# A change to a kernel

A Trainium2 kernel in raw Bass. Each change is traced through the code before it is run; then its result is given, and at the end why.

## The inputs

From the reference program:

~~~python
D_MODEL = 1024
BATCH = 1
SEQ = 256
DEPTH = 1
HEAD_DIM = 64
DIL_GROUPS = ((128, 1), (512, 4), (2048, 16))
A_HEADS_PER_GROUP = 4
A_HEADS = A_HEADS_PER_GROUP * len(DIL_GROUPS)
A_OUT = A_HEADS_PER_GROUP * HEAD_DIM
B_HEADS = 4
B_V_DIM = 2 * HEAD_DIM
B_OUT = B_HEADS * B_V_DIM
C_HEADS = 4
C_OUT = C_HEADS * HEAD_DIM
IDX_HEADS = 8
IDX_DIM = 64
TOPK_MAX = 256
D_FF = 2816
NUM_BUCKETS = 32
MAX_DISTANCE = 2048
BIAS_HEADS = A_HEADS + B_HEADS + C_HEADS
Q_BLOCK = 128
RMS_EPS = 1e-6
A_QKV_COLS = 3 * A_HEADS * HEAD_DIM
B_QK_COLS = 4 * B_HEADS * HEAD_DIM
B_V_COLS = B_HEADS * B_V_DIM
C_COLS = C_HEADS * HEAD_DIM + 2 * HEAD_DIM
IDX_COLS = IDX_HEADS * IDX_DIM + IDX_DIM + IDX_HEADS
GATE_COLS = 3 * D_MODEL
N_IN = A_QKV_COLS + B_QK_COLS + B_V_COLS + C_COLS + IDX_COLS + GATE_COLS
CTX_LEN = 256
GRID_W = 64
HY_WIDTH = 512
HY_BANDS = 16
HY_EMB = 2 * HY_BANDS + 1
HY_FILTER_ORDER = 64
HY_DECAY_TARGET = 1e-2
HY_DECAY_SHORT = 0.3
HY_DECAY_LONG = 1.5
def setup_inputs(seed=0):
    out = dict(first_inputs(seed))
    for name, value in second_inputs(seed + 1).items():
        if name != "x":
            out[name + "_2"] = value
    return out
def setup_inputs(seed=0):
    import zlib
    import numpy as np
    out = dict(_drawn_inputs(seed))
    spreads = {}
    factors = {'diff_lambda': 3.464,
     'hy_conv_b_2': 3.187,
     'hy_ffn_b1_2': 4.201,
     'hy_ffn_b2_2': 2.736,
     'hy_freq_2': 7.518,
     'rw_ln_b_2': 7.163}
    for name, (base, spread) in spreads.items():
        noise = np.random.default_rng([zlib.crc32(name.encode()), seed]).standard_normal(out[name].shape)
        drawn = base * np.exp(spread * noise) if base else spread * noise
        out[name] = jnp.asarray(drawn.astype(out[name].dtype))
    for name, factor in factors.items():
        out[name] = (out[name] * factor).astype(out[name].dtype)
    return out
~~~

## The kernel

This version passes the check below. Parts that the changes do not touch are left out, as marked.

~~~python
import math
from contextlib import ExitStack
import concourse.bass as bass
import numpy as np
from concourse import mybir
P = 128
T = 256
TT = T // P
D = 1024
KC = D // P
D_FF = 2816
FC = D_FF // P
HD = 64
# ... lines 14 to 25 left out
RW_WIDTH = 512
# ... lines 27 to 41 left out
        self.src, self.first = [], {}
    def mark(self, name):
        self.first[name] = len(self.src)
# ... lines 45 to 78 left out
class Chain:
    def __init__(self, eng, sem):
        self.eng, self.sem, self.n = eng, sem, 0
    def __call__(self, ins):
        self.n += 1
        ins.then_inc(self.sem, 1)
        self.eng.wait_ge(self.sem, self.n)
    def add(self, ins):
        self.n += 1
        ins.then_inc(self.sem, 1)
    def sync(self):
        self.eng.wait_ge(self.sem, self.n)
# ... lines 91 to 141 left out
    xn, ss, ps = g.xn, g.ss, g.ps
# ... lines 143 to 181 left out
        self.nc, self.g, self.S, self.src, self.xn, self.j = nc, g, S, src, xn, j
# ... lines 183 to 201 left out
        t, half = q // 2, q % 2
# ... lines 203 to 207 left out
        t, half = q // 2, q % 2
# ... lines 209 to 227 left out
    order = [(0, 0), (1, 0), (0, 1), (1, 1)]
    def __init__(self, nc, g, S, src, gain, pair, first):
        self.nc, self.g, self.S, self.src, self.gain, self.pair, self.first = nc, g, S, src, gain, pair, first
    def quarter(self, q, k):
        t, half = self.order[q]
# ... lines 233 to 236 left out
        for q, (t, half) in enumerate(self.order):
# ... lines 238 to 244 left out
        nc, g, S = self.nc, self.g, self.S
# ... lines 246 to 258 left out
        nc, g, S = self.nc, self.g, self.S
# ... lines 260 to 271 left out
def setup_phase(nc, g, I):
    with ExitStack() as ctx:
        S = Sems(nc, ctx, "setup")
        rows = ctx.enter_context(nc.sbuf_tensor("vec_rows", [P, 2, P], F32))
        buckets = ctx.enter_context(nc.sbuf_tensor("buckets", [NUM_BUCKETS, BIAS_HEADS + DIST], F32))
        dmask = ctx.enter_context(nc.sbuf_tensor("dist_mask", [BIAS_HEADS, DIST], F32))
        wide = ctx.enter_context(nc.sbuf_tensor("wide_rows", [12, T], F32))
        dbias = g.dist_bias
        lamv = ctx.enter_context(nc.sbuf_tensor("lam_rows", [P, 4 * HD + 8], F32))
# ... lines 281 to 327 left out
            nc.tensor.transpose(g.ps[:, 1, 0:NB], rows[0:NB, 1, :], g.ident[0:NB, 0:NB]).then_inc(S["cols"], 1)
# ... lines 329 to 352 left out
        S = Sems(nc, ctx, name)
# ... lines 354 to 359 left out
        xt, ps = g.xt2, g.ps
        first = g.stream.first[name]
# ... lines 362 to 365 left out
        tiles = list(range(first, down0 + pairs))
# ... lines 367 to 496 left out
        self.nc, self.g, self.S, self.pr, self.parts, self.i0, self.n = nc, g, S, pr, parts, i0, n
# ... lines 498 to 538 left out
QT_CHUNKS = ([(A_COL + P * i, "qk_gain", 0 if i < 6 else 1) for i in range(12)]
# ... lines 540 to 543 left out
def mixer_phase(nc, g):
    with ExitStack() as ctx:
        S = Sems(nc, ctx, "mix")
        def sb(name, shape):
            return ctx.enter_context(nc.sbuf_tensor(name, shape, F32))
        pr = sb("proj", [P, TT, N_IN])
        ps = g.ps
# ... lines 551 to 553 left out
        with ExitStack() as inner:
# ... lines 555 to 574 left out
            def _(act):
                entry.act(act)
                act.wait_ge(S1["rstd"], 1)
                def copy(k):
                    wait_used(g, act, in0 + k)
                    dst, src = copy_out(k)
                    for t in range(TT):
                        ins = nc.scalar.activation(dst[:, t], src[:, t], ACT.Copy, scale=g.ss[:, 6 + t:7 + t])
                    ins.then_inc(S1["copied"], 1)
# ... lines 584 to 591 left out
def mixer_attention(nc, g, pr, gate0, n_gates):
    with ExitStack() as ctx:
        S = Sems(nc, ctx, "att")
        def sb(name, shape):
            return ctx.enter_context(nc.sbuf_tensor(name, shape, F32))
        ps = g.ps
        qt = sb("qt", [P, len(QT_CHUNKS), T])
        hs = sb("head_sums", [P, TT, 48])
        parts = [ctx.enter_context(nc.sbuf_tensor(f"gate_{part}", [P, 2, WT // 4], F32R)) for part in ("whi", "wlo")]
        gates = Gates(nc, g, S, pr, parts, gate0, n_gates)
        with ExitStack() as inner:
# ... lines 603 to 618 left out
            order = plain + [i for i in range(len(QT_CHUNKS)) if i not in plain]
# ... lines 620 to 686 left out
                    nc.vector.tensor_copy(bias_pairs[:, n], ps[:, 4 + n % 3, :]).then_inc(S1["flipped"], 1)
# ... lines 688 to 736 left out
        S = Sems(nc, ctx, "idx")
        def sb(name, shape):
            return ctx.enter_context(nc.sbuf_tensor(name, shape, F32))
        relu = sb("relu", [P, 2, 2, T])
        wix = sb("wix", [P, TT, IDX_HEADS])
        ps = g.ps
# ... lines 743 to 800 left out
        ch(nc.vector.match_replace(out=wk, in_to_replace=top[:], in_values=src, imm_value=-3e38))
# ... lines 802 to 816 left out
def softmax_units(nc, g, pr, qt, score, keep, gates):
    with ExitStack() as ctx:
        S = Sems(nc, ctx, "sm")
        def sb(name, shape):
            return ctx.enter_context(nc.sbuf_tensor(name, shape, F32))
# ... lines 822 to 825 left out
        ps, o = g.ps, g.o
# ... lines 827 to 860 left out
        def _(pe):
# ... lines 862 to 886 left out
            def outputs(i):
# ... lines 888 to 891 left out
                for j in range(n_turn[u]):
                    for kt in range(t + 1):
# ... lines 894 to 898 left out
                        first = n == 0 if joint else kt == 0
# ... lines 900 to 1034 left out
def column_product(nc, g, pe, i, bank, entry=None):
# ... lines 1036 to 1051 left out
def turn_rows(nc, g, pe, S, src, dst_name, n, bank0=0):
    q = 0
    for t in range(TT):
        for half in range(n // 4):
# ... lines 1056 to 1062 left out
def turned_place(g, dst, q, n, bank0=0):
    t, half = q // (n // 4), q % (n // 4)
    return (dst[:, 4 * half:4 * half + 4, P * t:P * t + P],
            g.ps[:, bank0 + q % 2, :].rearrange("p (k n) -> p k n", k=4))
def turned_hi(nc, g, act, S, pair, dst_name, n, bank0=0):
# ... lines 1068 to 1070 left out
def turned_lo(nc, g, dve, S, pair, dst_name, n, bank0=0):
# ... lines 1072 to 1078 left out
        S = Sems(nc, ctx, "mo")
        def sb(name, shape):
            return ctx.enter_context(nc.sbuf_tensor(name, shape, F32))
        ps, o = g.ps, g.o
# ... lines 1083 to 1261 left out
def token_product(nc, g, pe, lhs, i0, n_tiles, k0=0):
# ... lines 1263 to 1279 left out
    def sb(name, shape):
        return ctx.enter_context(nc.sbuf_tensor(name, shape, F32))
    g.ps = ctx.enter_context(nc.psum_tensor("ps", [P, 8, 512], F32))
# ... lines 1283 to 1288 left out
    g.scale, g.shift = sb("scale", [P, 3, KC]), sb("shift", [P, 3, KC])
# ... lines 1290 to 1309 left out
def first_block(nc, g, I, ctx, dump=None):
    with ExitStack() as mine:
        def sb(name, shape):
            return mine.enter_context(nc.sbuf_tensor(name, shape, F32))
# ... lines 1314 to 1344 left out
CH = 32
NCH = T // CH
PAIRS = 4
# ... lines 1348 to 1369 left out
class Modulation:
# ... lines 1371 to 1373 left out
        def sb(nm, shape, scope=ctx):
            return scope.enter_context(nc.sbuf_tensor(f"{name}_{nm}", shape, F32))
        self.nc, self.g, self.I, self.S, self.ps = nc, g, I, S, g.ps
        n, self.of, self.step_of = 0, {}, {}
# ... lines 1378 to 1382 left out
        self.csil, self.rows = sb("csil", [P, KC, 32]), sb("mod_rows", [P, 2, 256])
# ... lines 1384 to 1391 left out
        self.sums = self.inorm[0:96].rearrange("r (j p) -> r j p", j=4)
# ... lines 1393 to 1398 left out
        I, S = self.I, self.S
# ... lines 1400 to 1420 left out
        S = self.S
# ... lines 1422 to 1437 left out
        S = self.S
# ... lines 1439 to 1441 left out
    def pe(self, pe, k):
        S, ps, mm_, fz = self.S, self.ps, self.nc.tensor.matmul, self.fz
# ... lines 1444 to 1545 left out
        S, nc, g = self.S, self.nc, self.g
# ... lines 1547 to 1550 left out
        S, nc = self.S, self.nc
# ... lines 1552 to 1570 left out
    def pool(self, pool):
        S, tt = self.S, self.nc.gpsimd.tensor_tensor
        ch = Chain(pool, S["pool"])
# ... lines 1574 to 1581 left out
        S, g, ps, v, arg, k2 = self.S, self.g, self.ps, self.nc.vector, self.arg, self.k2
# ... lines 1583 to 1616 left out
        S, g, v = self.S, self.g, self.nc.vector
# ... lines 1618 to 1637 left out
def feature_product(g, nc, pe, S, i0, n_chunks, x, banks=4, after={}):
# ... lines 1639 to 1658 left out
def mix_neighbours(v, ch, dst, src, own, prev, nxt, add=None):
# ... lines 1660 to 1669 left out
class UnitKeys:
    def __init__(self, nc, g, I, S, sb, keys, banks, squares=None):
        self.nc, self.g, self.I, self.S, self.keys, self.banks = nc, g, I, S, keys, banks
        self.squares, self.norm = squares or sb("key_squares", [P, PAIRS, T]), sb("key_norm", [RW_HEADS, 2, T])
        self.sum, self.back = sb("head_sum", [P, PAIRS * RW_HEADS]), sb("head_back", [RW_HEADS, RW_WIDTH])
    def load(self, sp):
        sp.dma_start(self.sum[:], self.I["k_headsum"]).then_inc(self.S["key_consts"], 16)
# ... lines 1677 to 1713 left out
def context_phase(nc, g, I, z):
    with ExitStack() as ctx:
        S = Sems(nc, ctx, "ctx")
        def sb(name, shape):
            return ctx.enter_context(nc.sbuf_tensor(name, shape, F32))
        raw, table = sb("ctx_raw", [P, 9, T]), sb("ctx_table", [P, 1])
# ... lines 1720 to 1723 left out
        tiles = range(i0, i0 + 5)
# ... lines 1725 to 1740 left out
        def _(act):
# ... lines 1742 to 1744 left out
            def copy_out(k):
                for n in range(2 * k, min(2 * k + 2, 9)):
                    wait_feature(g, act, S, i0, n, 8)
                    nc.scalar.copy(raw[:, n, :], g.ps[:, n % 4, 0:T]).then_inc(S["fcopied"], 1)
# ... lines 1749 to 1786 left out
def project_phase(nc, g, I, z, zh, yh):
    with ExitStack() as ctx:
        S = Sems(nc, ctx, "proj2")
        def sb(name, shape):
            return ctx.enter_context(nc.sbuf_tensor("pj_" + name, shape, F32))
        raw = sb("raw", [P, 4, T])
# ... lines 1793 to 1796 left out
        ps, hs = g.ps, g.hs
        i0 = g.stream.first["w_in_2"]
        nf, banks = HYC + RWC, 3
        tiles = range(i0, i0 + nf // 2)
# ... lines 1801 to 1811 left out
        def _(pe):
            mm_ = nc.tensor.matmul
# ... lines 1814 to 1853 left out
        def _(act):
            def copy_out(k):
                for n in (2 * k, 2 * k + 1):
# ... lines 1857 to 1859 left out
                    nc.scalar.copy(raw[:, n % 4, :], ps[:, n % banks, 0:T]).then_inc(S["fcopied"], 1)
                if k == 5:
                    act.wait_ge(S["zturn"], 1)
                    for t in range(TT):
                        nc.scalar.copy(zt[:, t], ps[:, 4 + t, :]).then_inc(S["zt"], 1)
# ... lines 1865 to 1874 left out
        def _(dve):
# ... lines 1876 to 1888 left out
            def multiply(h):
                cols = slice(T * h, T * h + T)
# ... lines 1891 to 1897 left out
                v.tensor_tensor(ys[:, 2:4, cols], ys[:, 2:4, cols], cross[:, 2:4], ALU.add).then_inc(S["ys"], 1)
# ... lines 1899 to 1925 left out
def recurrence_phase(nc, g, I, z, store, ctx_only, name):
    with ExitStack() as ctx:
        def sb(n, shape):
            return ctx.enter_context(nc.sbuf_tensor(f"{name}_{n}", shape, F32))
        ar, bk = sb("ar", [P, PAIRS, 2, T]), sb("bk", [P, PAIRS, 2, T])
        tok = sb("tok", [P, 3, TT, RW_WIDTH])
        pc = sb("pc", [P, PAIRS, NCH])
        part = {"tm": sb("tm", [P, NCH, PAIRS, HD]), "rm": sb("rm", [P, NCH, PAIRS, HD])}
        if not ctx_only:
            part |= {"g1": sb("g1", [P, PAIRS, T]), "g2": sb("g2", [P, TT, RW_HEADS, P])}
# ... lines 1936 to 1940 left out
def recurrence_inputs(nc, g, I, z, ar, bk, tok, pc, store, part, st, ctx_only, name, d):
    with ExitStack() as ctx:
        S = Sems(nc, ctx, name + "i")
        def sb(nm, shape):
            return ctx.enter_context(nc.sbuf_tensor(f"{name}i_{nm}", shape, F32))
# ... lines 1946 to 1949 left out
        ps, kk = g.ps, g.kk
        turn0 = 2 if d else 6
        before = States(nc, g, S, store, part, st, ctx_only, 0) if d else None
# ... lines 1953 to 1960 left out
        first, last = (CH - 1, 0) if d else (0, CH - 1)
# ... lines 1962 to 1992 left out
        def _(act):
# ... lines 1994 to 2003 left out
            nc.scalar.activation(grown[:], cum[:], ACT.Exp, scale=DECAY).then_inc(S["exp"], 1)
            nc.scalar.activation(shrunk[:], cum[:], ACT.Exp, scale=-DECAY).then_inc(S["exp"], 1)
            nc.scalar.activation(pc[:], chunked(cum[:])[:, :, :, last], ACT.Exp, scale=DECAY).then_inc(S["exp"], 1)
            q = 0
            for j in range(d, 4):
                for t in range(TT):
                    act.wait_ge(S["tokturn"], q + 1)
                    dst = store["v"][:, t, :] if j == 0 else tok[:, j - 1, t, :]
                    nc.scalar.copy(dst, ps[:, turn0 + q % 2, :]).then_inc(S["tokcopy"], 1)
# ... lines 2013 to 2032 left out
        def _(dve):
# ... lines 2034 to 2057 left out
            ch.add(v.tensor_copy(chunked(ar[:, :, 0, :])[:, :, :, first], chunked(kk[:])[:, :, :, first]))
            v.tensor_tensor(chunked(ar[:, :, 0, :])[:, :, :, later], chunked(kk[:])[:, :, :, later],
                            chunked(grown[:])[:, :, :, sooner], ALU.mult).then_inc(S["ready"], 1)
            move_state()
            dve.wait_ge(S["exp"], 2)
            ch.sync()
            v.tensor_tensor(bk[:, :, 0, :], rated[:], shrunk[:], ALU.mult).then_inc(S["bk"], 1)
            move_state()
            dve.wait_ge(S["keys"], 1)
            ch(v.tensor_tensor(bk[:, :, 1, :], keys[:], shrunk[:], ALU.mult))
            move_state()
            dve.wait_ge(S["exp"], 3)
            dve.wait_ge(S["ready"], 2)
            v.tensor_tensor(chunked(ebk[:, 1]), chunked(bk[:, :, 1, :]), pc[:].unsqueeze(3).to_broadcast([P, PAIRS, NCH, CH]),
                            ALU.mult).then_inc(S["ready"], 1)
            if not ctx_only:
                ch(v.tensor_tensor(ar[:, :, 1, :], r, grown[:], ALU.mult))
            if d and not ctx_only:
# ... lines 2076 to 2082 stand in the diff
            return ctx.enter_context(nc.sbuf_tensor(f"{name}c_{nm}", shape, F32))
        S = Sems(nc, ctx, name + "c")
        ps, v = g.ps, nc.vector
# ... lines 2086 to 2130 stand in the diff
            def by_chunks(out, hs, left, right):
# ... lines 2132 to 2146 stand in the diff
                                for e in range(2):
# ... lines 2148 to 2154 stand in the diff
                                        mm = mm_(out[:, 64:96], bb[:, 0], a[:, 0], start=True, stop=True)
                                    elif kind == 1:
                                        mm = mm_(out[:, 64:128], bb[:, 0], a[:, 0:2], start=True, stop=True)
# ... lines 2158 to 2352 stand in the diff
        self.nc, self.g, self.S, self.store, self.part, self.st, self.ctx_only, self.d = nc, g, S, store, part, st, ctx_only, d
        self.moves = NCH if ctx_only else NCH - 1
    def chunk(self, n):
        return NCH - 1 - n if self.d else n
    def pe_step(self, pe, n):
        nc, S, st, ps, part = self.nc, self.S, self.st, self.g.ps, self.part
        k = self.chunk(n)
        pe.wait_ge(S["state"], n + 1)
        if n < self.moves:
            for pr in range(PAIRS):
                for par in range(2):
                    lo = HD * par
                    o0 = 256 * (n % 2) + pr * HD
                    mm = nc.tensor.matmul(ps[lo:lo + HD, 6, o0:o0 + HD], part["tm"][lo:lo + HD, k, pr],
                                          st[lo:lo + HD, n, pr], start=True, stop=True)
            mm.then_inc(S["moved"], 1)
        if self.ctx_only:
# ... lines 2370 to 2372 left out
        for par in range(2):
            h = 2 * pr_of + par
            nc.tensor.matmul(ps[:, par, 256 * of_t + HD * pr_of:256 * of_t + HD * pr_of + HD], part["g2"][:, of_t, 4 * (pr_of // 2) + 2 * par + pr_of % 2],
                             self.store["v"][:, of_t, HD * h:HD * h + HD], start=n == 0, stop=False, skip_group_check=True)
        for pr in range(PAIRS):
            for par in range(2):
                lo = HD * par
                mm = nc.tensor.matmul(ps[CH * c:CH * c + CH, par, 256 * t + HD * pr:256 * t + HD * pr + HD],
                                      part["g1"][lo:lo + HD, pr, CH * k:CH * k + CH], st[lo:lo + HD, n, pr],
# ... lines 2382 to 2389 left out
    def dve_step(self, dve, n):
        dve.wait_ge(self.S["moved"], n + 1)
        dst = self.store["carry"][:, self.d] if n == NCH - 1 else self.st[:, n + 1]
        o0 = 256 * (n % 2)
        self.nc.vector.tensor_tensor(dst, self.g.ps[:, 6, o0:o0 + 256].rearrange("p (c e) -> p c e", e=HD),
                                     self.part["rm"][:, self.chunk(n)], ALU.add).then_inc(self.S["state"], 1)
# ... lines 2396 to 2407 left out
        S = Sems(nc, ctx, name + "s")
# ... lines 2409 to 2433 left out
def merge_phase(nc, g, I, z, yh, store):
    with ExitStack() as ctx:
        S = Sems(nc, ctx, "mg")
        def sb(name, shape):
            return ctx.enter_context(nc.sbuf_tensor("mg_" + name, shape, F32))
# ... lines 2439 to 2448 left out
        ps, v = g.ps, nc.vector
# ... lines 2450 to 2476 left out
        def _(pe):
            mm_ = nc.tensor.matmul
# ... lines 2479 to 2528 left out
        def _(act):
# ... lines 2530 to 2542 left out
            nc.scalar.copy(g.xt2[0][:, 0:4], yh[:]).then_inc(S["yh_hi"], 1)
# ... lines 2544 to 2546 left out
            for t in range(TT):
                nc.scalar.copy(*branch_rows(0, t)).then_inc(S["yt_hi"], 1)
            split_hi(nc, g, act, out0 + 1)
            def hi(q):
                act.wait_ge(S["mt_turned"], q + 1)
                nc.scalar.copy(*turned_mixed(0, q)).then_inc(S["mt_hi"], 1)
# ... lines 2553 to 2657 left out
def router_phase(nc, g, I, xet, mt, aff):
    with ExitStack() as ctx:
        S = Sems(nc, ctx, "rt")
        def sb(name, shape):
            return ctx.enter_context(nc.sbuf_tensor("rt_" + name, shape, F32))
        rw, iota = sb("w", [P, KC, NE]), g.iota
        st, at = sb("st", [P, TT, 4]), sb("at", [NE, T])
# ... lines 2665 to 2669 left out
        ps, v = g.ps, nc.vector
        gain, shift = g.scale[:, 2, :], g.shift[:, 2, :]
        zero = g.xquarter[:].rearrange("p a n -> p (a n)")
# ... lines 2673 to 2681 left out
        def _(pe):
# ... lines 2683 to 2702 left out
            pe.wait_ge(S["slots"], 1)
# ... lines 2704 to 2717 left out
        def _(act):
            act.wait_ge(S["turned"], 1)
            for k in range(4, 8):
                ins = nc.scalar.activation(xt[:, k], ps[:, k // 2, T * (k % 2):T * (k % 2) + T], ACT.Identity,
                                           scale=gain[:, k:k + 1], bias=shift[:, k:k + 1])
# ... lines 2723 to 2728 left out
            for t in range(TT):
                nc.scalar.copy(xn_hi[:, t], g.xn[:, t]).then_inc(S["xn_hi"], 1)
        @block.gpsimd
        def _(pool):
            nc.gpsimd.memset(zero, 0.0).then_inc(S["zeroed"], 1)
# ... lines 2734 to 2738 left out
        def _(dve):
# ... lines 2740 to 2753 left out
            v.tensor_tensor(aff[:], aff[:], st[:, :, 3:4].to_broadcast([P, TT, NE]), ALU.mult).then_inc(S["aff"], 1)
# ... lines 2755 to 2758 left out
            v.tensor_tensor(sel[:, 0], sel[:, 0], sel[:, 2], ALU.mult).then_inc(S["slots"], 1)
# ... lines 2760 to 2762 left out
            for t in range(TT):
                v.tensor_tensor(pick[:, t], mt[:, t].unsqueeze(2).to_broadcast([P, NE, CAP]),
                                iota[:].unsqueeze(1).to_broadcast([P, NE, CAP]), ALU.is_equal).then_inc(S["pick"], 1)
# ... lines 2766 to 2769 left out
def expert_phase(nc, g, I, xet, mt, aff, out_dram):
    with ExitStack() as ctx:
        S = Sems(nc, ctx, "ex")
        def sb(name, shape):
            return ctx.enter_context(nc.sbuf_tensor("ex_" + name, shape, F32))
# ... lines 2775 to 2781 left out
        ps, v = g.ps, nc.vector
# ... lines 2783 to 2788 left out
        def _(sp):
            for n in range(EX_LATE, NE * TPE, 2):
# ... lines 2791 to 2793 left out
                if n == ER:
                    sp.dma_start(post[:], g.post_dram[0:1, 1].to_broadcast([P, D])).then_inc(S["post"], 16)
# ... lines 2796 to 2800 left out
        def _(pe):
            mm_ = nc.tensor.matmul
            def expert(e):
# ... lines 2804 to 2819 left out
                for c in range(4):
                    cols = hid[:].rearrange("s (p h) -> s h p", h=4)[:, c, :]
# ... lines 2822 to 2861 left out
        def _(dve):
# ... lines 2863 to 2883 left out
            for t in range(TT):
# ... lines 2885 to 2888 left out
                bank = ps[:, 2 * t:2 * t + 2, :].rearrange("p b n -> p (b n)")
                ch(v.scalar_tensor_tensor(tmp[:, t], bank, ss[:, 4 + t:5 + t], post[:], ALU.mult, ALU.mult))
                v.tensor_tensor(g.x[:, t], g.x[:, t], tmp[:, t], ALU.add).then_inc(S["done"], 1)
def second_block(nc, g, I, out_dram, dump=None):
    with ExitStack() as ctx:
        def sb(name, shape):
            return ctx.enter_context(nc.sbuf_tensor(name, shape, F32))
# ... lines 2896 to 2936 left out
def constants_2():
# ... lines 2938 to 2942 left out
    blk16 = i // 16 == j // 16
    masks = []
# ... lines 2945 to 2949 left out
    blkmask = p[:, None] // CH == p[None, :] // CH
# ... lines 2951 to 2984 left out
    g.I = I
# ... lines 2986 to 2999 left out
    arrays, I = {}, {}
# ... lines 3001 to 3003 left out
        I[name] = nc.dram_tensor(f"in_{name}", a.shape, mybir.dt.from_np(a.dtype), kind="ExternalInput").ap()
    for name, a in (constants() | constants_2()).items():
        arrays[name] = a
        I[name] = nc.dram_tensor(name, a.shape, mybir.dt.from_np(a.dtype), kind="ExternalInput").ap()
# ... lines 3008 to 3011 left out
~~~

## The check

Each version is built for the chip and then run in the instruction-level simulator with its race detector on. The run must end, and the outputs must be finite and agree with the reference within bounds. A version can fail by a data race, a semaphore race, a deadlock, NaN or inf, wrong values, a read of memory that it has not written, or a refusal by the build. The simulator fills memory that was never written with NaN and refuses most reads of bytes that still belong to an earlier tile.

## Change 1, to the kernel above

~~~diff
--- before.py
+++ after.py
@@ -2076,7 +2076,8 @@
                 before.dve_outputs(dve)
             if not ctx_only:
                 dve.wait_ge(S["keys_kept"], 1)
-CHUNK_ROUNDS = 10
+CHUNK_ROUNDS = 11
+BEHIND = 5
 def recurrence_chunks(nc, g, ar, bk, tok, pc, store, part, ctx_only, name, d):
     with ExitStack() as ctx:
         def sb(nm, shape):
@@ -2086,45 +2087,59 @@
         tm, rm, vtok = part["tm"], part["rm"], store["v"]
         n_raw = 96 if ctx_only else 160
         wide = HD if ctx_only else HD + CH
-        raw = sb("raw", [P, 2, 4, 5 * CH])
-        off = sb("off", [P, 2, 4, CH])
-        spread = sb("spread", [P, 2, 2, 4, P])
-        factor = sb("factor", [P, 2, 4, CH])
-        flipped = sb("flipped", [P, 2, 3, 4, CH])
-        addend, two = sb("addend", [P, 2, 2, 4, CH]), sb("two", [P, 2, 2, 4, CH])
-        yt3 = sb("yt3", [P, 2, 4, CH])
-        f1, coupled, ftil = (sb(nm, [P, 2, 4, wide]) for nm in ("f1", "coupled", "ftil"))
-        km = coupled[:, :, :, 0:HD]
-        g2c = None if ctx_only else sb("g2c", [P, 2, 4, CH])
+        its = [(t, h4) for t in range(TT) for h4 in range(2)]
+        NQ = len(its)
+        raw = sb("raw", [P, NQ, 4, 5 * CH])
+        off = sb("off", [P, NQ, 4, CH])
+        both = sb("both", [P, NQ, 8 * P])
+        front = sb("front", [P, NQ, 12 * CH])
+        pair = sb("pair", [P, NQ, 2, 4, CH])
         eye = g.pat[:, 0:CH]
-        its = [(t, h4) for t in range(TT) for h4 in range(2)]
-        by_dve = [3, 2, 2, 2, 1, 0, 0, 1, 1 if ctx_only else 2, 1 if ctx_only else 2]
+        RAW, SPREAD, FLIPPED, TWO, LOW3, FTIL, KM = 1, 2, 4, 6, 7, 8, 9
+        G2 = KM if ctx_only else KM + 1
+        KEPT, HIGH, YT3, FACTOR, F1, COUPLED, RM = 2, 3, 6, 7, 8, 9, 10
         block = ctx.enter_context(nc.Block(no_gpsimd_drain=True))
+        def by_heads(x):
+            return x.rearrange("p (h n) -> p h n", h=4)
+        def spread(q):
+            return both[:, q].rearrange("p (k h n) -> p k h n", k=2, h=4)
+        def factor(q):
+            return by_heads(both[:, q, 0:P])
+        def coupled(q):
+            return by_heads(both[:, q, P:P + 4 * wide])
+        def ftil(q):
+            return by_heads(both[:, q, 4 * P:4 * P + 4 * wide])
+        def flipped(q):
+            return front[:, q].rearrange("p (k c j) -> p k c j", k=3, c=4)
+        def f1(q):
+            return by_heads(front[:, q, 0:4 * wide])
+        def yt3(q):
+            return pair[:, q, 0]
+        def g2c(q):
+            return pair[:, q, 1]
         def order():
-            for it in range(0, len(its), 2):
-                for r in range(CHUNK_ROUNDS):
-                    for j in range(2):
-                        yield its[it + j], r, it + j
+            for step in range(CHUNK_ROUNDS + BEHIND):
+                for q in range(len(its)):
+                    r = step - BEHIND * (q // 2)
+                    if 0 <= r < CHUNK_ROUNDS:
+                        yield q, r
         def group(i):
             return slice(CH * i, CH * i + CH)
-        def evacuated(n, r):
-            return (n // 2) * sum(by_dve) + sum(by_dve[:r])
         def head_columns(h4, hs):
             h = 4 * h4 + 2 * (hs % 2) + hs // 2
             return slice(HD * h, HD * h + HD)
-        def bank(h4, r):
-            return 4 * h4 + 3 - r % 2
-        def spread_mask(x, n):
-            return x.rearrange("p (c j) -> p c j", c=4).unsqueeze(1).to_broadcast([P, n, 4, CH])
-        def spread_places(s, r):
+        def bank(q, r):
+            return ps[:, 2 * q + (r + 1) % 2, :]
+        def own(q):
+            return ps[:, 2 * q:2 * q + 2, :].rearrange("p e (k n) -> p (e k) n", k=2)
+        def moved(q):
+            return ps[:, 2 * q:2 * q + 2, :].rearrange("p b (c n) -> p (b c) n", c=2)
+        def slots(q, r):
+            return by_heads(bank(q, r)[:, 0:4 * wide])
+        def spread_places(q, r):
             first, k0, n = {1: (0, 0, 8), 2: (P, 0, 8), 3: (P, 1, 4)}[r]
-            return (ps[:, bank(s, r), first:first + CH * n].rearrange("p (m j) -> p m j", j=CH),
-                    spread[:, s].rearrange("p k m (c j) -> p (k m) c j", c=4)[:, 4 * k0:4 * k0 + n])
-        def spread_low(s, r):
-            packed, places = spread_places(s, r)
-            n, rows = packed.shape[1], slice(0, HD)
-            mask = g.blkmask[rows, 0:HD].rearrange("p (c j) -> p c j", c=2).unsqueeze(1).to_broadcast([HD, n, 2, CH])
-            return v.tensor_tensor(places[rows, :, 0:2], packed[rows].unsqueeze(2).to_broadcast([HD, n, 2, CH]), mask, ALU.mult)
+            return (bank(q, r)[:, first:first + CH * n].rearrange("p (m j) -> p m j", j=CH),
+                    both[:, q].rearrange("p (m c j) -> p m c j", m=8, c=4)[:, 4 * k0:4 * k0 + n])
         @block.tensor
         def _(pe):
             mm_ = nc.tensor.matmul
@@ -2132,15 +2147,10 @@
                 for c in range(4):
                     mm = mm_(out[group(c), wide * hs:wide * hs + wide], left[group(c)], right[group(c)], start=True, stop=True)
                 return mm
-            for (t, h4), r, n in order():
-                s, out = h4, ps[:, bank(h4, r), :]
-                if r or n >= 2:
-                    pe.wait_ge(S[f"evacuated{h4}"], evacuated(n, r))
-                if 1 <= r <= 4:
-                    pe.wait_ge(S[f"spread_high{h4}"], 4 * (n // 2) + r)
+            for q, r in order():
+                (t, h4), out = its[q], bank(q, r)
+                by_dve, by_act = S[f"by_dve{q}"], S[f"by_act{q}"]
                 if r == 0:
-                    if n >= 2:
-                        pe.wait_ge(S[f"rm_copied{h4}"], n // 2)
                     for k in range(2):
                         for kind in range(2 if ctx_only else 3):
                             for c in range(4):
@@ -2148,7 +2158,7 @@
                                     half, pr = slice(HD * e, HD * e + HD), 2 * h4 + k
                                     tok_c = slice(P * t + CH * c, P * t + CH * c + CH)
                                     a, bb = ar[half, pr, :, tok_c], bk[half, pr, :, tok_c]
-                                    out = ps[group(c), 4 * h4 + e, 256 * k:256 * k + n_raw]
+                                    out = ps[group(c), 2 * q + e, 256 * k:256 * k + n_raw]
                                     if kind == 0:
                                         mm = mm_(out[:, 0:64], a[:, 0], bb[:, 0:2], start=True, stop=True)
                                     elif ctx_only:
@@ -2158,195 +2168,196 @@
                                     else:
                                         mm = mm_(out[:, 128:160], bb[:, 1], a[:, 1], start=True, stop=True)
                 elif r == 1:
-                    a16, b16 = raw[:, s, :, 0:CH], raw[:, s, :, 2 * CH:3 * CH]
+                    pe.wait_ge(by_dve, SPREAD)
+                    pe.wait_ge(by_act, KEPT)
+                    a16, b16 = raw[:, q, :, 0:CH], raw[:, q, :, 2 * CH:3 * CH]
                     for hs in range(4):
-                        mm_(out[group(hs), 0:P], b16[:, hs], spread[:, s, 0, hs], start=True, stop=True)
+                        mm_(out[group(hs), 0:P], b16[:, hs], spread(q)[:, 0, hs], start=True, stop=True)
                     for hs in range(4):
-                        mm_(out[group(hs), P:2 * P], a16[:, hs], spread[:, s, 1, hs], start=True, stop=True)
+                        mm_(out[group(hs), P:2 * P], a16[:, hs], spread(q)[:, 1, hs], start=True, stop=True)
                     for hs in range(4):
-                        mm = mm_(out[group(hs), 2 * P:3 * P], eye, spread[:, s, 1, hs], start=True, stop=True)
+                        mm = mm_(out[group(hs), 2 * P:3 * P], eye, spread(q)[:, 1, hs], start=True, stop=True)
                 elif r == 2:
-                    a2, b2, yt1 = flipped[:, s, 0], flipped[:, s, 1], flipped[:, s, 2]
+                    pe.wait_ge(by_dve, FLIPPED)
+                    pe.wait_ge(by_act, HIGH + 0)
+                    a2, b2, yt1 = flipped(q)[:, 0], flipped(q)[:, 1], flipped(q)[:, 2]
                     for c in range(4):
-                        mm_(out[group(c), 0:P], yt1[:, c], spread[:, s, 0, c], start=True, stop=True)
+                        mm_(out[group(c), 0:P], yt1[:, c], spread(q)[:, 0, c], start=True, stop=True)
                     for c in range(4):
-                        mm_(out[group(c), P:2 * P], a2[:, c], spread[:, s, 1, c], start=True, stop=False)
+                        mm_(out[group(c), P:2 * P], a2[:, c], spread(q)[:, 1, c], start=True, stop=False)
                     for c in range(4):
                         mm_(out[group(c), P:2 * P], eye, g.ident[:], start=False, stop=True)
                     for c in range(4):
-                        mm = mm_(out[group(c), 2 * P:3 * P], b2[:, c], spread[:, s, 0, c], start=True, stop=True)
+                        mm = mm_(out[group(c), 2 * P:3 * P], b2[:, c], spread(q)[:, 0, c], start=True, stop=True)
                 elif r == 3:
-                    y2, b4 = two[:, s, 0], two[:, s, 1]
+                    pe.wait_ge(by_dve, TWO)
+                    pe.wait_ge(by_act, HIGH + 1)
+                    y2, b4 = pair[:, q, 0], pair[:, q, 1]
                     for hs in range(4):
-                        mm_(out[group(hs), 0:P], y2[:, hs], spread[:, s, 0, hs], start=True, stop=True)
+                        mm_(out[group(hs), 0:P], y2[:, hs], spread(q)[:, 0, hs], start=True, stop=True)
                     for hs in range(4):
-                        mm_(out[group(hs), P:2 * P], b4[:, hs], spread[:, s, 1, hs], start=True, stop=False)
+                        mm_(out[group(hs), P:2 * P], b4[:, hs], spread(q)[:, 1, hs], start=True, stop=False)
                     for hs in range(4):
                         mm = mm_(out[group(hs), P:2 * P], eye, g.ident[:], start=False, stop=True)
                 elif r == 4:
+                    pe.wait_ge(by_dve, LOW3)
+                    pe.wait_ge(by_act, YT3)
                     for c in range(4):
-                        mm = mm_(out[group(c), 0:P], yt3[:, s, c], spread[:, s, 1, c], start=True, stop=True)
+                        mm = mm_(out[group(c), 0:P], yt3(q)[:, c], spread(q)[:, 1, c], start=True, stop=True)
                 elif r == 5:
+                    pe.wait_ge(by_act, FACTOR)
                     if not ctx_only:
-                        pe.wait_ge(S[f"joined{h4}"], n // 2 + 1)
+                        pe.wait_ge(S["joined"], q + 1)
                     for hs in range(4):
-                        right = tok[:, 1, t, head_columns(h4, hs)] if ctx_only else f1[:, s, hs]
-                        mm = by_chunks(out, hs, factor[:, s, hs], right)
+                        right = tok[:, 1, t, head_columns(h4, hs)] if ctx_only else f1(q)[:, hs]
+                        mm = by_chunks(out, hs, factor(q)[:, hs], right)
                 elif r == 6:
-                    pe.wait_ge(S[f"f1_copied{h4}"], n // 2 + 1)
+                    pe.wait_ge(by_act, F1)
                     for hs in range(4):
-                        mm = by_chunks(out, hs, off[:, s, hs], f1[:, s, hs])
+                        mm = by_chunks(out, hs, off[:, q, hs], f1(q)[:, hs])
                 elif r == 7:
-                    pe.wait_ge(S[f"coupled{h4}"], n // 2 + 1)
+                    pe.wait_ge(by_act, COUPLED)
                     for hs in range(4):
-                        mm = by_chunks(out, hs, factor[:, s, hs], coupled[:, s, hs])
+                        mm = by_chunks(out, hs, factor(q)[:, hs], coupled(q)[:, hs])
                 elif r == 8:
+                    pe.wait_ge(by_dve, FTIL)
                     for hs in range(4):
-                        mm = by_chunks(out, hs, raw[:, s, hs, CH:2 * CH], ftil[:, s, hs])
+                        mm = by_chunks(out, hs, raw[:, q, hs, CH:2 * CH], ftil(q)[:, hs])
+                elif r == 9:
+                    pe.wait_ge(by_dve, KM)
+                    for k in range(2):
+                        for c in range(4):
+                            for e in range(2):
+                                hs, rows, half = 2 * e + k, group(c), slice(HD * e, HD * e + HD)
+                                o0 = P * c + HD * k
+                                mm = mm_(out[half, o0:o0 + HD], coupled(q)[rows, hs, 0:HD], vtok[rows, t, head_columns(h4, hs)],
+                                         start=True, stop=True)
                 else:
+                    pe.wait_ge(by_dve, G2)
+                    pe.wait_ge(by_act, RM)
                     for k in range(2):
-                        for moved in (True, False):
-                            for c in range(4):
-                                for e in range(2):
-                                    hs, rows, half = 2 * e + k, group(c), slice(HD * e, HD * e + HD)
-                                    cols, out = head_columns(h4, hs), ps[half, 4 * h4 + c, :]
-                                    if moved:
-                                        mm = mm_(out[:, 96 * k:96 * k + wide], tok[rows, 0, t, cols], ftil[rows, s, hs], start=True, stop=True)
-                                    else:
-                                        mm = mm_(out[:, 192 + HD * k:192 + HD * k + HD], km[rows, s, hs], vtok[rows, t, cols],
-                                                 start=True, stop=True)
-                mm.then_inc(S[f"pe{h4}"], 1)
+                        for c in range(4):
+                            for e in range(2):
+                                hs, rows, half = 2 * e + k, group(c), slice(HD * e, HD * e + HD)
+                                mm = mm_(moved(q)[half, c, 96 * k:96 * k + wide], tok[rows, 0, t, head_columns(h4, hs)], ftil(q)[rows, hs],
+                                         start=True, stop=True)
+                mm.then_inc(S[f"pe{q}"], 1)
             if not ctx_only:
-                pe.wait_ge(S["g2_spread"], len(its))
-        def slots(h4, r):
-            return ps[:, bank(h4, r), 0:4 * wide].rearrange("p (h n) -> p h n", h=4)
+                pe.wait_ge(S["g2_spread"], NQ)
         @block.scalar
         def _(act):
-            for (t, h4), r, n in order():
-                if r in (4, 7, 8):
+            nc.scalar.activation(pair[:, :, 1], eye.unsqueeze(1).unsqueeze(1).to_broadcast([P, NQ, 4, CH]), ACT.Copy, scale=-1.0
+                                 ).then_inc(S["minus"], 1)
+            over, edge = (slice(0, 16), 0) if d else (slice(16, CH), CH - 1)
+            for q, r in order():
+                (t, h4), done = its[q], S[f"by_act{q}"]
+                if r in (7, 8, 10):
                     continue
-                b, s = 4 * h4, h4
+                act.wait_ge(S[f"pe{q}"], r + 1)
                 if r == 0:
-                    act.wait_ge(S["zeros"], 1)
-                    act.wait_ge(S[f"evacuated{h4}"], evacuated(n, 0) + 1)
+                    act.wait_ge(S["zeros"], q + 1)
+                    act.wait_ge(S[f"by_dve{q}"], RAW)
                     for c in range(4):
-                        ins = nc.scalar.copy(spread[group(c), s, 1, :, group(c)], raw[group(c), s, :, 2 * CH:3 * CH])
-                    ins.then_inc(S[f"spread_high{h4}"], 1)
-                    continue
-                if r < 4:
-                    packed, places = spread_places(s, r)
-                    act.wait_ge(S[f"pe{h4}"], CHUNK_ROUNDS * (n // 2) + r + 1)
+                        ins = nc.scalar.copy(spread(q)[group(c), 1, :, group(c)], raw[group(c), q, :, 2 * CH:3 * CH])
+                    ins.then_inc(done, 1)
+                    act.wait_ge(S[f"by_dve{q}"], SPREAD)
+                    ins = nc.scalar.activation(off[:, q, :, over], own(q)[:, :, over], ACT.Copy,
+                                               scale=g.masks[:, d, 160 + edge:161 + edge])
+                elif r <= 3:
+                    packed, places = spread_places(q, r)
                     for c in (2, 3):
                         ins = nc.scalar.copy(places[group(c), :, c], packed[group(c)])
-                    ins.then_inc(S[f"spread_high{h4}"], 1)
-                    continue
-                if r == 5:
-                    act.wait_ge(S[f"pe{h4}"], CHUNK_ROUNDS * (n // 2) + 6)
-                    nc.scalar.copy(f1[:, s], slots(h4, r)).then_inc(S[f"f1_copied{h4}"], 1)
+                    if r == 3:
+                        ins.then_inc(done, 1)
+                        act.wait_ge(S[f"by_dve{q}"], LOW3)
+                        ins = nc.scalar.copy(yt3(q).rearrange("p c j -> p (c j)"), bank(q, r)[:, 0:P])
+                elif r == 4:
+                    ins = nc.scalar.copy(both[:, q, 0:P], bank(q, r)[:, 0:P])
+                elif r == 5:
+                    ins = nc.scalar.copy(front[:, q, 0:4 * wide], bank(q, r)[:, 0:4 * wide])
                 elif r == 6:
-                    act.wait_ge(S[f"pe{h4}"], CHUNK_ROUNDS * (n // 2) + 7)
-                    nc.scalar.copy(coupled[:, s], slots(h4, r)).then_inc(S[f"coupled{h4}"], 1)
+                    ins = nc.scalar.copy(both[:, q, P:P + 4 * wide], bank(q, r)[:, 0:4 * wide])
                 else:
-                    act.wait_ge(S[f"evacuated{h4}"], evacuated(n + 2, 0))
-                    nc.scalar.copy(rm[:, 4 * t:4 * t + 4, 2 * h4:2 * h4 + 2],
-                                   ps[:, b:b + 4, 192:320].rearrange("p c (k e) -> p c k e", k=2)).then_inc(S[f"rm_copied{h4}"], 1)
-            act.wait_ge(S["rm_copied0"], 2)
-            act.wait_ge(S["rm_copied1"], 2)
+                    ins = nc.scalar.copy(rm[:, 4 * t:4 * t + 4, 2 * h4:2 * h4 + 2],
+                                         bank(q, r).rearrange("p (c k e) -> p c k e", c=4, k=2))
+                ins.then_inc(done, 1)
         @block.gpsimd
         def _(pool):
-            tt, copy = nc.gpsimd.tensor_tensor, nc.gpsimd.tensor_copy
-            def expand(n):
-                t, s = its[n]
-                pool.wait_ge(S[f"evacuated{s}"], evacuated(n, 1))
-                tt(addend[:, s, 0], raw[:, s, :, 0:CH], eye.unsqueeze(1).to_broadcast([P, 4, CH]), ALU.add
-                   ).then_inc(S[f"expanded{s}"], 1)
-                if not ctx_only:
-                    if n >= 2:
-                        pool.wait_ge(S[f"evacuated{s}"], evacuated(n - 2, 8))
-                    kt = tok[:, 1, t, 256 * s:256 * s + 256].rearrange("p (k e n) -> p e k n", k=2, e=2)
-                    copy(f1[:, s, :, 0:HD].rearrange("p (e k) n -> p e k n", e=2), kt)
-                    copy(f1[:, s, :, HD:wide], raw[:, s, :, 96:128]).then_inc(S[f"joined{s}"], 1)
-            def expand_g2(n):
-                t, h4 = its[n]
-                pool.wait_ge(S[f"evacuated{h4}"], evacuated(n, 9))
-                for hs in range(4):
-                    ins = tt(part["g2"][:, t, 4 * h4 + hs].rearrange("p (c j) -> p c j", c=4), g2c[:, h4, hs].unsqueeze(1).to_broadcast([P, 4, CH]),
-                             g.blkmask[:].rearrange("p (c j) -> p c j", c=4), ALU.mult)
-                ins.then_inc(S["g2_spread"], 1)
-            nc.gpsimd.memset(spread[:, :, 1], 0.0).then_inc(S["zeros"], 1)
-            expand(0)
-            expand(1)
+            tt, copy, zero = nc.gpsimd.tensor_tensor, nc.gpsimd.tensor_copy, nc.gpsimd.memset
+            for q in range(NQ):
+                zero(off[:, q], 0.0)
+                zero(both[:, q, 4 * P:8 * P], 0.0).then_inc(S["zeros"], 1)
+            for q in range(NQ):
+                pool.wait_ge(S[f"by_dve{q}"], RAW)
+                tt(pair[:, q, 0], raw[:, q, :, 0:CH], eye.unsqueeze(1).to_broadcast([P, 4, CH]), ALU.add
+                   ).then_inc(S["expanded"], 1)
+            if not ctx_only:
+                for q, (t, h4) in enumerate(its):
+                    pool.wait_ge(S[f"pe{q}"], 3)
+                    kt = tok[:, 1, t, 256 * h4:256 * h4 + 256].rearrange("p (k e n) -> p e k n", k=2, e=2)
+                    copy(f1(q)[:, :, 0:HD].rearrange("p (e k) n -> p e k n", e=2), kt)
+                    copy(f1(q)[:, :, HD:wide], raw[:, q, :, 96:128]).then_inc(S["joined"], 1)
             for pr in range(PAIRS):
                 tt(tm[:, :, pr], g.ident2[:].unsqueeze(1).to_broadcast([P, NCH, HD]),
                    pc[:, pr].unsqueeze(2).to_broadcast([P, NCH, HD]), ALU.mult).then_inc(S["diagonal"], 1)
             if not ctx_only:
-                expand_g2(0)
-                expand_g2(1)
-            expand(2)
-            expand(3)
-            if not ctx_only:
-                expand_g2(2)
-                expand_g2(3)
+                for q, (t, h4) in enumerate(its):
+                    pool.wait_ge(S[f"by_dve{q}"], G2)
+                    tt(part["g2"][:, t, 4 * h4:4 * h4 + 4].rearrange("p h (c j) -> p h c j", c=4),
+                       g2c(q).unsqueeze(2).to_broadcast([P, 4, 4, CH]),
+                       g.blkmask[:].rearrange("p (c j) -> p c j", c=4).unsqueeze(1).to_broadcast([P, 4, 4, CH]),
+                       ALU.mult).then_inc(S["g2_spread"], 1)
         @block.vector
         def _(dve):
-            ch = Chain(dve, S["dve"])
-            for s in range(2):
-                ch(v.tensor_scalar(addend[:, s, 1], eye.unsqueeze(1).to_broadcast([P, 4, CH]), -1.0, None, ALU.mult))
-            for (t, h4), r, n in order():
-                b, s = 4 * h4, h4
-                if not by_dve[r]:
+            def spread_low(q, r):
+                packed, places = spread_places(q, r)
+                n, rows = packed.shape[1], slice(0, HD)
+                mask = g.blkmask[rows, 0:HD].rearrange("p (c j) -> p c j", c=2).unsqueeze(1).to_broadcast([HD, n, 2, CH])
+                return v.tensor_tensor(places[rows, :, 0:2], packed[rows].unsqueeze(2).to_broadcast([HD, n, 2, CH]), mask, ALU.mult)
+            for q, r in order():
+                (t, h4), done = its[q], S[f"by_dve{q}"]
+                if r in (4, 5, 6, 9):
                     continue
-                dve.wait_ge(S[f"pe{h4}"], CHUNK_ROUNDS * (n // 2) + r + 1)
-                done = S[f"evacuated{h4}"]
-                flat = ps[:, bank(h4, r), :]
+                dve.wait_ge(S[f"pe{q}"], r + 1)
                 if r == 0:
-                    own = ps[:, b:b + 2, :].rearrange("p e (k n) -> p (e k) n", k=2)
-                    v.tensor_tensor(raw[:, s, :, 0:n_raw], own[:, :, 0:n_raw], g.masks[:, d, 0:n_raw].unsqueeze(1).to_broadcast([P, 4, n_raw]),
+                    v.tensor_tensor(raw[:, q, :, 0:n_raw], own(q)[:, :, 0:n_raw], g.masks[:, d, 0:n_raw].unsqueeze(1).to_broadcast([P, 4, n_raw]),
                                     ALU.mult).then_inc(done, 1)
-                    v.tensor_tensor(spread[:, s, 0].rearrange("p h (c j) -> p h c j", c=4),
-                                    own[:, :, 0:CH].unsqueeze(2).to_broadcast([P, 4, 4, CH]),
-                                    spread_mask(g.blk16[:, d], 4), ALU.mult).then_inc(done, 1)
-                    ins = v.tensor_tensor(off[:, s], own[:, :, 0:CH], g.masks[:, d, 160:192].unsqueeze(1).to_broadcast([P, 4, CH]), ALU.mult)
+                    ins = v.tensor_tensor(spread(q)[:, 0].rearrange("p h (c j) -> p h c j", c=4),
+                                          own(q)[:, :, 0:CH].unsqueeze(2).to_broadcast([P, 4, 4, CH]),
+                                          g.blk16[:, d].rearrange("p (c j) -> p c j", c=4).unsqueeze(1).to_broadcast([P, 4, 4, CH]), ALU.mult)
                 elif r == 1:
-                    spread_low(s, r).then_inc(done, 1)
-                    dve.wait_ge(S[f"spread_high{h4}"], 4 * (n // 2) + 2)
-                    ins = v.tensor_tensor(flipped[:, s], flat[:, 0:3 * P].rearrange("p (k c j) -> p k c j", k=3, c=4),
+                    spread_low(q, r).then_inc(done, 1)
+                    dve.wait_ge(S[f"by_act{q}"], HIGH)
+                    ins = v.tensor_tensor(flipped(q), bank(q, r)[:, 0:3 * P].rearrange("p (k c j) -> p k c j", k=3, c=4),
                                           g.pat[:, 64:160].rearrange("p (k j) -> p k j", k=3).unsqueeze(2).to_broadcast([P, 3, 4, CH]), ALU.add)
                 elif r == 2:
-                    dve.wait_ge(S[f"expanded{h4}"], n // 2 + 1)
-                    spread_low(s, r).then_inc(done, 1)
-                    dve.wait_ge(S[f"spread_high{h4}"], 4 * (n // 2) + 3)
-                    ins = v.tensor_tensor(two[:, s].rearrange("p k h j -> p (k h j)"), flat[:, 0:2 * P],
-                                          addend[:, s].rearrange("p k h j -> p (k h j)"), ALU.add)
+                    spread_low(q, r).then_inc(done, 1)
+                    dve.wait_ge(S[f"by_act{q}"], HIGH + 1)
+                    dve.wait_ge(S["expanded"], q + 1)
+                    dve.wait_ge(S["minus"], 1)
+                    flat = pair[:, q].rearrange("p k h j -> p (k h j)")
+                    ins = v.tensor_tensor(flat, bank(q, r)[:, 0:2 * P], flat, ALU.add)
                 elif r == 3:
-                    spread_low(s, r).then_inc(done, 1)
-                    dve.wait_ge(S[f"spread_high{h4}"], 4 * (n // 2) + 4)
-                    ins = v.tensor_copy(yt3[:, s].rearrange("p c j -> p (c j)"), flat[:, 0:P])
-                elif r == 4:
-                    ins = v.tensor_copy(factor[:, s].rearrange("p h j -> p (h j)"), flat[:, 0:P])
+                    ins = spread_low(q, r)
                 elif r == 7:
-                    ins = v.tensor_tensor(ftil[:, s], slots(h4, r), f1[:, s], ALU.add)
+                    ins = v.tensor_tensor(ftil(q), slots(q, r), f1(q), ALU.add)
                 elif r == 8:
                     kt = tok[:, 2, t, 256 * h4:256 * h4 + 256].rearrange("p (k e n) -> p e k n", k=2, e=2)
-                    ins = v.tensor_tensor(km[:, s].rearrange("p (e k) n -> p e k n", e=2),
-                                          slots(h4, r)[:, :, 0:HD].rearrange("p (e k) n -> p e k n", e=2), kt, ALU.add)
+                    ins = v.tensor_tensor(coupled(q)[:, :, 0:HD].rearrange("p (e k) n -> p e k n", e=2),
+                                          slots(q, r)[:, :, 0:HD].rearrange("p (e k) n -> p e k n", e=2), kt, ALU.add)
                     if not ctx_only:
                         ins.then_inc(done, 1)
-                        if n >= 2:
-                            dve.wait_ge(S["g2_spread"], n - 1)
-                        ins = v.tensor_tensor(g2c[:, s], slots(h4, r)[:, :, HD:wide], raw[:, s, :, 128:160], ALU.add)
+                        ins = v.tensor_tensor(g2c(q), slots(q, r)[:, :, HD:wide], raw[:, q, :, 128:160], ALU.add)
                 else:
-                    if n < 2:
-                        dve.wait_ge(S["diagonal"], PAIRS)
+                    dve.wait_ge(S["diagonal"], PAIRS)
                     part_tm = tm[:, 4 * t:4 * t + 4, 2 * h4:2 * h4 + 2]
-                    out = ps[:, b:b + 4, 0:192].rearrange("p c (k n) -> p c k n", k=2)
+                    out = moved(q)[:, :, 0:192].rearrange("p c (k n) -> p c k n", k=2)
                     ins = v.tensor_tensor(part_tm, out[:, :, :, 0:HD], part_tm, ALU.add)
                     if not ctx_only:
-                        ins.then_inc(done, 1)
-                        own = slice(P * t, P * t + P)
-                        ins = v.tensor_tensor(part["g1"][:, 2 * h4:2 * h4 + 2, own].rearrange("p k (c j) -> p k c j", c=4),
-                                              ps[:, b:b + 4, 0:192].rearrange("p c (k n) -> p k c n", k=2)[:, :, :, HD:wide],
-                                              ar[:, 2 * h4:2 * h4 + 2, 1, own].rearrange("p k (c j) -> p k c j", c=4), ALU.add)
+                        own_t = slice(P * t, P * t + P)
+                        ins = v.tensor_tensor(part["g1"][:, 2 * h4:2 * h4 + 2, own_t].rearrange("p k (c j) -> p k c j", c=4),
+                                              out.rearrange("p c k n -> p k c n")[:, :, :, HD:wide],
+                                              ar[:, 2 * h4:2 * h4 + 2, 1, own_t].rearrange("p k (c j) -> p k c j", c=4), ALU.add)
                 ins.then_inc(done, 1)
 class States:
     def __init__(self, nc, g, S, store, part, st, ctx_only, d):
~~~

### Trace

1. The hunks, in order.
 - Constants: `CHUNK_ROUNDS` goes from 10 to 11, and `BEHIND = 5` is new.
 - Buffers: `raw` and `off` grow to four slots; `both`, `front` and `pair` replace `spread`, `factor`, `flipped`, `addend`, `two`, `yt3`, `f1`, `coupled`, `ftil` and `g2c`. New count names run from `RAW` to `RM`.
 - Helpers: `order()` yields `(q, r)` in staggered steps. `bank`, `own`, `moved` and `slots` give each `q` the PSUM banks 2q and 2q+1.
 - PE: waits move to `by_dve{q}`, `by_act{q}` and `joined`; the old last round splits into rounds 9 and 10.
 - ACT: a new `minus` write, `off` now made here, and `yt3` and factor copies moved here.
 - Pool: memsets with `zeros`, then all of `expanded`, all of `joined`, `diagonal`, `g2_spread`.
 - DVE: rounds 0 to 3, 7, 8 and 10.

2. `by_act{q}` counts. Round 0 adds 1 and 1 (2 = `KEPT`), round 1 gives 3 (`HIGH`), round 2 gives 4 (`HIGH + 1`), round 3 gives 5 and 6 (`YT3`), round 4 gives 7 (`FACTOR`), 5 gives 8 (`F1`), 6 gives 9 (`COUPLED`), 9 gives 10 (`RM`). Every constant matches.

3. `by_dve{q}` counts. Round 0 gives 1 and 2 (`RAW`, `SPREAD`), round 1 gives 3 and 4 (`FLIPPED`), round 2 gives 5 and 6 (`TWO`), round 3 gives 7 (`LOW3`), round 7 gives 8 (`FTIL`), round 8 gives 9 (`KM`), and 10 when not `ctx_only` (`G2`). With `ctx_only`, `G2 = KM = 9`. These match too.

4. Does an alias in `both` destroy live data? `spread` covers columns 0–511 and 512–1023. `factor` takes 0–127 at round 4, after `pe{q}` reached 5; `spread` half 0 was last read in round 3. `coupled` takes 128–511 with wide 96, and is written after `pe{q}` 7. `ftil` takes 512–895, written after `pe{q}` 8, while half 1 was last read in round 4. `km` overwrites `coupled` after `pe{q}` 9, and its last reader is round 7. The aliases are ordered by `dve.wait_ge(S[f"pe{q}"], r + 1)` and ACT's equal wait.

5. `front` and `pair`. `f1` and `flipped` each fill 384 columns. Pool overwrites `flipped` after `pool.wait_ge(S[f"pe{q}"], 3)`, so round 2, its reader, is done. `pair` half 0 is addend, `y2`, then `yt3`, the last written after `pe{q}` 4. Half 1 is the minus eye, `b4`, then `g2c`. The in-place add waits on both `expanded` and `minus`. No unwritten read shows here.

6. PSUM banks. Round 0 uses 2q and 2q+1; rounds 1, 3, 5, 7, 9 use 2q and rounds 2, 4, 6, 8 use 2q+1. Round 1 waits on `SPREAD` and `KEPT`, so both banks are evacuated. DVE's `spread_low` reads partitions 0–63 while ACT reads 64–127 of the same bank; the Trainium skill, on PSUM, states that different quadrants of one bank run clean. The full-height read that follows on DVE waits on `HIGH`. In round 3 ACT waits on `LOW3` before its full-height `yt3` read. Round 9 writes 2q while `g2c` may still read 2q+1, a different bank. Round 10 waits on `G2` and `RM`. No collision is found.

7. Operands. Pool touches only SBUF: `off`, `both`, `pair`, `raw`, `tok`, `front`, `tm`, `part["g2"]`, `pc`, `g.pat` (as `eye`), `g.ident2` and `g.blkmask`. The ACT reads of `own(q)` and the mask column as a scale are ordinary. Growth from the old sizes, per partition: the old set is 33,792 bytes (5120+1024+8192+1024+3072+2048+2048+1024+9216+1024), the new 38,912 (10240+2048+16384+6144+4096). The growth is 5,120 bytes, and the phase's total cannot be formed from the printed lines.

8. The stagger, by hand. `r = step - BEHIND * (q // 2)`. Steps 0 to 4 yield only q = 0 and 1, with r = 0 to 4. Step 5 yields (0,5), (1,5), (2,0), (3,0), in that order. Step 10 yields (0,10), (1,10), (2,5), (3,5). Step 15 yields (2,10), (3,10). PE, ACT and DVE all follow this one order, so a wait on an earlier item of the same list is safe. Pool does not follow it, so its order must be compared separately.

9. Pool's order. After four pairs of memsets it runs `for q in range(NQ): pool.wait_ge(S[f"by_dve{q}"], RAW)` for q = 0, 1, 2, 3, incrementing `expanded`. Only after all four does the `if not ctx_only` loop start, which increments `joined`. Question: is `joined` needed by PE before `by_dve2` can reach `RAW`?

10. PE at step 5, first item (0,5): `pe.wait_ge(by_act, FACTOR)` is met after ACT's round 4 of q = 0. Then, when not `ctx_only`, comes `pe.wait_ge(S["joined"], q + 1)`, that is `joined >= 1`. The first such increment stands in Pool's program after the `expanded` item of q = 3. Pool has passed q = 0 and 1 (`by_dve0` and `by_dve1` reached 1 in step 0) and now waits for `by_dve2 >= 1`.

11. Who increments `by_dve2`? Only DVE's items with q = 2, the first being (2,0), preceded by `dve.wait_ge(S[f"pe{q}"], r + 1)`, that is `pe2 >= 1`. `pe2` is incremented by `mm.then_inc(S[f"pe{q}"], 1)` at the end of PE's item (2,0). That item stands after (0,5) and (1,5) in PE's list, and PE is stopped at (0,5). The cycle is PE (0,5) → `joined` → Pool's `expanded` of q = 2 → `by_dve2` → DVE (2,0) → `pe2` → PE (2,0) → PE (0,5). All values are zero at that point and no other printed line increments them.

12. Could a queue's freedom break the cycle? The semaphore waits are in each engine's own instruction stream. The Trainium skill's TensorE page allows only a weight load to be pulled ahead, with matmuls staying in program order. The item (2,0) therefore cannot finish ahead of (0,5).

13. Does the cycle occur with `ctx_only`? There `joined` is not waited on: round 5 takes `tok` as its right operand. Pool blocks at q = 2 without harming PE, because DVE's round 2 of q = 0 needs only `expanded >= 1`. DVE's `diagonal` wait is at step 10, by which time `by_dve2` and `by_dve3` have reached `RAW` at step 5. That variant runs on. The other variant is real: `part |= {"g1": ..., "g2": ...}` and `States` with `part["g1"]` exist only for it, though the callers are left out.

14. Remaining places. `off` is zeroed before the `both` memset whose increment ACT awaits, on the same Pool queue; each core takes its own partitions in order, so the increment of the second covers the first. `g2_spread` waits on `G2` and PE waits on `NQ` of them at its end, which would close.

15. Weighing. Counts, aliases and banks agree, so no race, wrong value or unwritten read is seen before the stall. The cycle in steps 10 and 11 holds on every schedule of a phase that is not `ctx_only`. The residual doubt is the unseen space total. The forecast is a deadlock at round 5 of q = 0.

Verdict before the run: it deadlocks (chance of passing: 3 in 100).

### Result

The version failed with a data race.

~~~text
PsumBankConflict: PSUM bank conflict (core 0): PE WRITE(ps) and the earlier PE WRITE(ps) both use PSUM bank 0, partitions 0-31, and nothing orders them: the earlier instruction is PE instruction #5586 and engine PE is only synchronized with PE instructions through #5545. PSUM collision: two Tensor Engine matmuls from different row tiles (stationary operands at SBUF partitions 0 and 32, tiling mode 32x64) write the same PSUM bank quadrant (partitions 0-63 and 0-63) without ordering. The PE array runs different row tiles of one tiling mode concurrently; on trn2 this is NRT error 1004 (PSUM_COLLISION) at 4 or more fp32 columns per matmul and silently wrong sums at 1-2 columns.
Prior Instruction I-9485 :  PE Matmult wait:S[rc0c_by_dve0]>=9 out=[dt.float32@ps_set:[[4096, 64], [1, 64]]] in=[dt.float32@vtok_set:[[1024, 32], [1, 64]], dt.float32@rc0c_both_set+128:[[4096, 32], [1, 64]]] start_tensor_calc=True stop_tensor_calc=True tile_size=(32, 64) tile_position=(0, 0) 
Current Instruction I-9487 :  PE Matmult out=[dt.float32@ps_set+128:[[4096, 64], [1, 64]]] in=[dt.float32@vtok_set+32768:[[1024, 32], [1, 64]], dt.float32@rc0c_both_set+131200:[[4096, 32], [1, 64]]] start_tensor_calc=True stop_tensor_calc=True tile_size=(32, 64) tile_position=(32, 0) 
~~~

## Trying a fix

Both writes in the message are PE round 9 of q = 0, behind `by_dve0` >= 9 (`KM`). I-9485 is c = 0; I-9487, at output offset +128 = `P * c`, is c = 1. Their stationary operands start at partitions 0 and 32, yet both write partitions 0-63 of bank 0 with no wait between. The old last round gave each c its own bank; `o0 = P * c + HD * k` packs all four into one. Round 10 repeats the slip: `moved(q)` puts c = 0, 1 in bank 2q and c = 2, 3 in 2q+1. A repair here can wait on PE completion before another row tile enters the same bank and quadrants; more banks would take another q's. The `joined` cycle of steps 10 and 11 also stands when not `ctx_only`, so Pool must interleave `expanded` and `joined`.

~~~diff
--- before.py
+++ after.py
@@ -2148,4 +2148,5 @@
                     mm = mm_(out[group(c), wide * hs:wide * hs + wide], left[group(c)], right[group(c)], start=True, stop=True)
                 return mm
+            in_turn = Chain(pe, S["in_turn"])
             for q, r in order():
                 (t, h4), out = its[q], bank(q, r)
@@ -2226,6 +2227,6 @@
                 elif r == 9:
                     pe.wait_ge(by_dve, KM)
-                    for k in range(2):
-                        for c in range(4):
+                    for c in range(4):
+                        for k in range(2):
                             for e in range(2):
                                 hs, rows, half = 2 * e + k, group(c), slice(HD * e, HD * e + HD)
@@ -2233,13 +2234,17 @@
                                 mm = mm_(out[half, o0:o0 + HD], coupled(q)[rows, hs, 0:HD], vtok[rows, t, head_columns(h4, hs)],
                                          start=True, stop=True)
+                        if c < 3:
+                            in_turn(mm)
                 else:
                     pe.wait_ge(by_dve, G2)
                     pe.wait_ge(by_act, RM)
-                    for k in range(2):
-                        for c in range(4):
+                    for c in (0, 2, 1, 3):
+                        for k in range(2):
                             for e in range(2):
                                 hs, rows, half = 2 * e + k, group(c), slice(HD * e, HD * e + HD)
                                 mm = mm_(moved(q)[half, c, 96 * k:96 * k + wide], tok[rows, 0, t, head_columns(h4, hs)], ftil(q)[rows, hs],
                                          start=True, stop=True)
+                        if c == 2:
+                            in_turn(mm)
                 mm.then_inc(S[f"pe{q}"], 1)
             if not ctx_only:
@@ -2288,10 +2293,9 @@
                 zero(off[:, q], 0.0)
                 zero(both[:, q, 4 * P:8 * P], 0.0).then_inc(S["zeros"], 1)
-            for q in range(NQ):
+            for q, (t, h4) in enumerate(its):
                 pool.wait_ge(S[f"by_dve{q}"], RAW)
                 tt(pair[:, q, 0], raw[:, q, :, 0:CH], eye.unsqueeze(1).to_broadcast([P, 4, CH]), ALU.add
                    ).then_inc(S["expanded"], 1)
-            if not ctx_only:
-                for q, (t, h4) in enumerate(its):
+                if not ctx_only:
                     pool.wait_ge(S[f"pe{q}"], 3)
                     kt = tok[:, 1, t, 256 * h4:256 * h4 + 256].rearrange("p (k e n) -> p e k n", k=2, e=2)
~~~

Round 9 waits after c = 0, 1 and 2, and round 10 after c = 0 and 2, so row tiles meet in a bank only in order. The last matmul of each round still increments `pe{q}` alone. Pool now issues two `joined` increments before it waits for `by_dve2`, and `diagonal` still comes before step 10 needs it. Risks are that the left-out `Sems` refuses the new name, that the end of the block leaves `rm` unordered, or wrong values so far hidden. The patch will probably pass. Chance of passing: 77 in 100.

The patched version gave wrong values.

~~~text
output 0 (1, 256, 1024): relative error 7.855e-02 (under 2e-2 is asked for); farthest at (0, 85, 585): 1.210587501525879 for -1.3363765478134155
~~~

### A second try, on top of the first

The bank conflict is gone, and neither it nor the `joined` stall shows in this run, which reaches the outputs; the first fault hid another. Output 0 has relative error 7.855e-02. Before, `off` was `own` columns 0-31 times mask columns 160-191. In `own` the rows are tokens i of `a`, the columns tokens j of `bb`. With `d` = 0, `grown[sooner]` gives `a` the decay up to i - 1, so terms have j < i, and those crossing the 16-blocks lie at i >= 16, j < 16. The new `over, edge` line takes columns 16-31 and mask column 191, which is likely all zero, so `off` and its coupling in rounds 6 and 7 vanish. With `d` = 1 the sides reverse and the slip is mirrored. The two choices must be exchanged.

~~~diff
--- before.py
+++ after.py
@@ -2254,5 +2254,5 @@
             nc.scalar.activation(pair[:, :, 1], eye.unsqueeze(1).unsqueeze(1).to_broadcast([P, NQ, 4, CH]), ACT.Copy, scale=-1.0
                                  ).then_inc(S["minus"], 1)
-            over, edge = (slice(0, 16), 0) if d else (slice(16, CH), CH - 1)
+            over, edge = (slice(16, CH), CH - 1) if d else (slice(0, 16), 0)
             for q, r in order():
                 (t, h4), done = its[q], S[f"by_act{q}"]
~~~

For each `d` the copied half of `off` and the mask column then fall where the terms that cross the 16-blocks lie, and the zeroed half stays zero. Any sign in the mask is kept through the scale. No count, wait or byte changes. The risk is that the left-out mask is not constant along those columns, or that a second wrong value is hidden; the recounted layouts of `g1`, `rm` and `g2` agree with the old ones, so a pass is likely. Chance of passing: 87 in 100.

The patched version passed the check.

The passing run bears out both patches; the patched version was not run on a chip. It cures the faults and keeps `BEHIND` and 11 rounds; the added waits order the row tiles that share a bank, while in round 10 c = 0 and 2, and likewise 1 and 3, stay unordered in their separate banks. The first forecast's wait "after c = 0 and 2" is one wait, `if c == 2`. Pool's reorder was never tested alone. The zero mask column was a guess at left-out lines; only the exchange of `over, edge` is confirmed.

## Why change 1 failed

The rule is in the message and on the Trainium skill's PSUM page: different row tiles of one tiling mode may not write one bank × quadrant together. With 64 columns per matmul, that page measures error 1004, so a run on the chip can end with that error. The earlier kernel's `ps[half, 4 * h4 + c, :]` gave each row tile its own bank. `by_chunks` is safe because `out[group(c)]` gives each its own quadrant.

The second fault has its own rule: a masked product copied by halves must keep the half where the mask is not zero. The full product with mask columns 160 to 191 kept this before the change.

The trace in hindsight. Step 6 went wrong. "No collision is found" rested on PE against DVE and ACT; matmuls of one round were never compared with each other. Step 15 carried this into "Counts, aliases and banks agree", where the banks do not, and its forecast of a deadlock is not the failure that the run reported. Its "no race, wrong value or unwritten read is seen before the stall" passes over both the race and the wrong half of `off`. Program order on PE, which step 12 rightly uses for the cycle, does not keep row tiles apart: the TensorE page says such tiles run concurrently.

Step 13 is right that the cycle spares `ctx_only`, but its "That variant runs on" holds for the cycle alone, since round 9 has the bank conflict there too. The message stops at round 9 of q = 0, which the cycle of steps 10 and 11 would have prevented, so `rc0c` is likely a `ctx_only` call and stopped first.

That cycle follows from the printed code for the other variant, though no run reported it. The patched version lacks it: Pool increments `joined` for q = 0 and 1 before it waits for `by_dve2`.

Step 7 called the ACT reads of `own(q)` and the mask column ordinary, and no step asked which half of `off` is nonzero. The two runs of the fix differ in the `over, edge` line alone, and the values were wrong until its choices were exchanged.

To carry over. When matmuls over row slices shorter than 128 are regrouped into fewer PSUM banks, list row tile, tiling mode, bank and output quadrants for each, and check that different row tiles of one tiling mode never meet in one bank × quadrant without a wait or an explicit drain, even on one engine. When a full masked product becomes a partial copy, derive from the operands which half the mask keeps.
